# A change to a kernel

A Trainium2 kernel in raw Bass. Each change is traced through the code before it is run; then its result is given, and at the end why.

## The inputs

From the reference program:

~~~python
D_MODEL = 1024
BATCH = 1
SEQ = 256
DEPTH = 1
HEAD_DIM = 64
N_Q_HEADS = 8
N_KV_HEADS = 2
Q_PER_KV = N_Q_HEADS // N_KV_HEADS
ATTN_WIDTH = N_Q_HEADS * HEAD_DIM
KV_WIDTH = N_KV_HEADS * HEAD_DIM
WINDOW = 128
ATTN_BLOCK = WINDOW
ROPE_THETA = 10000.0
CONV_WIDTH = D_MODEL - ATTN_WIDTH
CONV_K = 3
IN_PROJ_WIDTH = ATTN_WIDTH + 2 * KV_WIDTH + 3 * CONV_WIDTH
SPLITS = (ATTN_WIDTH, ATTN_WIDTH + KV_WIDTH, ATTN_WIDTH + 2 * KV_WIDTH,
          ATTN_WIDTH + 2 * KV_WIDTH + CONV_WIDTH, ATTN_WIDTH + 2 * KV_WIDTH + 2 * CONV_WIDTH)
PEER_HEADS = 8
PEER_KEYS = 128
PEER_EXPERTS = PEER_KEYS * PEER_KEYS
PEER_TOPK = 16
PEER_QDIM = 256
PEER_HALF = PEER_QDIM // 2
PEER_CHUNK = 128
N_MOD = 6
EPS = 1e-6
NEG = -1e30
N_META = 16
S5_WIDTH = D_MODEL // 2
S5_GROUP = 16
S5_GROUPS = S5_WIDTH // S5_GROUP
S5_STATE = 64
DT_MIN = 1e-3
DT_MAX = 1e-1
M_HEADS = 4
M_DK = D_MODEL // 8
M_DV = D_MODEL // 4
M_QK_WIDTH = M_HEADS * M_DK
M_V_WIDTH = M_HEADS * M_DV
M_CHUNK = 64
def setup_inputs(seed=0):
    out = dict(first_inputs(seed))
    for name, value in second_inputs(seed + 1).items():
        if name != "x":
            out[name + "_2"] = value
    return out
def setup_inputs(seed=0):
    import zlib
    import numpy as np
    out = dict(_drawn_inputs(seed))
    spreads = {}
    factors = {'norm1_g': 6.857,
     'q_norm_g': 8.0,
     'k_norm_g': 8.0,
     'sinks': 64.0,
     'attn_out_g': 8.0,
     'conv_out_g': 8.0,
     'norm2_g': 8.0,
     'peer_wq': 3.906,
     'peer_subkeys': 3.933,
     'peer_u': 4.337,
     'peer_v': 3.873,
     'qk_conv_b_2': 8.0,
     's5_lambda_re_2': 64.0,
     's5_lambda_im_2': 58.248,
     's5_log_dt_2': 60.952,
     's5_b_re_2': 64.0,
     's5_b_im_2': 64.0,
     's5_c_re_2': 64.0,
     's5_c_im_2': 64.0,
     'm_norm_g_2': 7.803,
     'ln1_b_2': 2.681,
     'b_up_2': 4.607,
     'ln2_b_2': 2.759}
    for name, (base, spread) in spreads.items():
        noise = np.random.default_rng([zlib.crc32(name.encode()), seed]).standard_normal(out[name].shape)
        drawn = base * np.exp(spread * noise) if base else spread * noise
        out[name] = __import__('jax').numpy.asarray(drawn.astype(out[name].dtype))
    for name, factor in factors.items():
        out[name] = (out[name] * factor).astype(out[name].dtype)
    return out
~~~

## The kernel

This version passes the check below. Parts that the changes do not touch are left out, as marked.

~~~python
from contextlib import ExitStack
import math
import numpy as np
import concourse.bass as bass
from concourse import mybir
ALU = mybir.AluOpType
ACT = mybir.ActivationFunctionType
F32 = mybir.dt.float32
U32 = mybir.dt.uint32
I32 = mybir.dt.int32
X = mybir.AxisListType.X
P = 128
D = 1024
KD = D // P
SEQ = 256
TT = SEQ // P
META = 16
# ... lines 18 to 21 left out
AW = NQ * HD
QKW = (NQ + NKV) * HD
CW = D - AW
# ... lines 25 to 34 left out
FF = 4 * D
# ... lines 36 to 46 left out
NU = 5
NV = 7
ACC = 4
ROUTE = 2 * TOPK
EXPERTS = HEADS * TOPK
H2_BANK = (6, 0)
SUM_BANK = 2
WQB_AT = {2 * _i: _i for _i in range(8)}
# ... lines 55 to 61 stand in the diff
for _name, _w in PACK:
    PACK_AT[_name] = (PACK_W, PACK_W + _w)
    PACK_W += _w
U0, Q0, K0, V0, O0, IF0, GS0, GM0 = 0, 512, 1024, 1536, 2560, 3584, 3592, 4616
def plan():
    chunks, groups, lasts = [], [], []
    def add(name, w, c, n, k0=0, kt=KD, gs=(), last=None):
        chunks.append((name, w, k0, kt, c, n))
        groups.append(list(gs))
        lasts.append(last or (gs[-1] if gs else None))
    def ada(lo, hi, summed=True):
        for i in range(lo, hi):
# ... lines 74 to 80 stand in the diff
    conv(1, "cc")
    ada(5, 6)
    conv(2, "cu")
    ada(8, 9)
    conv(0, "cb")
    ada(9, 10)
    ada(6, 8, summed=False)
    add("out1", "w_out", 0, 512, gs=[("out1", 0)], last=("out1", 1))
    add("out1", "w_out", 512, 512, gs=[("out1", 2), ("ada", 6), ("ada", 7)], last=("out1", 3))
# ... lines 90 to 95 left out
    ada(10, 12)
# ... lines 97 to 99 left out
    for n in range(2):
        add("in2", "w_in_2", V0 + 512 * n, 512, gs=[("v2", 3 * n + t) for t in range(3)])
    for nm, c in (("o2", O0), ("gs", GS0), ("gm", GM0)):
        for n in range(2):
            add("in2", "w_in_2", c + 512 * n, 512, gs=[(nm, TT * n + t) for t in range(TT)])
    for n in range(2):
        add("glu", "s5_w_glu_2", D * n, D, kt=4, gs=[("glu", 4 * n + i) for i in range(4)])
# ... lines 107 to 112 left out
    for n in range(8):
        add("down", "w_down_2", 0, D, k0=4 * n, kt=4, gs=[])
# ... lines 115 to 121 left out
LAST_ADA = max(i for i, c in enumerate(CHUNKS) if c[0] == "ada")
# ... lines 123 to 126 left out
NARROW.update({("ada", _i): (0, 1) for _i in (10, 11)})
for _i in range(4):
    NARROW.update({("u0", _i): (6, 7), ("q20", _i): (6, 7), ("k20", _i): (0, 1)})
GROUP_BANK, GROUP_USE = {}, {}
_next, _uses = 0, [0] * 8
for _gs in GROUPS:
    for _g in _gs:
# ... lines 134 to 138 left out
        GROUP_BANK[_g], GROUP_USE[_g] = _bank, _uses[_bank]
        _uses[_bank] += 1
def build(nc, T, out):
    with ExitStack() as ctx:
        def sb(name, shape, dt=F32):
            return ctx.enter_context(nc.sbuf_tensor(name, shape, dt))
        def sem(name):
            return ctx.enter_context(nc.semaphore(name))
# ... lines 147 to 152 left out
        xres = sb("xres", [P, TT, D])
        featT = sb("featT", [P, KD, LEN])
        hbuf = sb("hbuf", [P, TT, D])
        modr = sb("modr", [P, 6 * D])
        wk = sb("work", [P, 8704])
        G = sb("gathered", [P, GW * D])
        vec = sb("vectors", [P, 4 * D])
        pack = sb("pack", [P, PACK_W])
        ident = sb("ident", [P, P])
        ones = sb("ones", [P, P])
# ... lines 163 to 165 left out
        quarter_rows = sb("quarter_rows", [P, P])
# ... lines 167 to 186 left out
        psum = ctx.enter_context(nc.psum_tensor("psum", [P, 8, 512], F32))
# ... lines 188 to 204 left out
        ada_part = vec[:, 2816:3840].rearrange("p (s n) -> p s n", s=2)
        rp = wk[:, 2304:3584].rearrange("p (n a b) -> p n a b", n=2, b=HD // 2)
        A1, A2, attn_g = vec[:, 0:D], vec[:, D:2 * D], vec[:, 2 * D:2 * D + AW]
        qg, kg = vec[:, 2560:2624], vec[:, 2624:2688]
        sinks = vec[:, 2688:2696]
        shift1, scale1, gate1, shift2, scale2, gate2 = (modr[:, D * i:D * (i + 1)] for i in range(6))
# ... lines 211 to 227 left out
        h2_rows = [psum[:, b:b + 2, :].rearrange("p b n -> p (b n)") for b in H2_BANK]
        diag = modr[:, 0:D].rearrange("p (s n) -> p s n", s=8)
        peer_out = modr[:, D:2 * D]
        ln0_g, ln0_b = vec[:, 0:D], vec[:, D:2 * D]
# ... lines 232 to 244 left out
        turn_a = modr[:, 4248:4792].rearrange("p (s i n) -> p s i n", s=2, i=SI)
        bdT = modr[:, 0:1024].rearrange("p (s q n) -> p s q n", s=2, q=4)
        cd = modr[:, 1024:2048].rearrange("p (s i n) -> p s i n", s=2, i=SI)
        qk_in = modr[:, 2048:4248].rearrange("p (m n) -> p m n", m=8)
        gyT = uT[:, :, META:LEN]
        row_a = modr[0:MH, 4792:5608].rearrange("p (s n) -> p s n", s=3)
        meta_part = modr[:, 5632:6144]
# ... lines 252 to 258 left out
        num_banks = [psum[:, b:b + 2, 0:DV + 1] for b in (6, 4)]
        QW = 4 * LEN
        s5t = [wk[:, QW * i:QW * (i + 1)].rearrange("p (i n) -> p i n", i=4) for i in range(8)]
        PT = wk[:, 0:3072].rearrange("p (b h n) -> p b h n", b=3, h=MH)
# ... lines 263 to 265 left out
        m_norm, ln1_g, ln1_b = vec[:, 0:D], vec[:, D:2 * D], vec[:, 2 * D:3 * D]
        ln2_g, ln2_b = modr[:, 0:D], modr[:, D:2 * D]
        fin = G[:, 0:2048].rearrange("p (t n) -> p t n", t=TT)
        ring_full = [sem(f"ring_full{i}") for i in range(RING + 1)]
        bank_full = [sem(f"bank_full{i}") for i in range(8)]
        bank_free = [sem(f"bank_free{i}") for i in range(8)]
        turned = sem("turned")
# ... lines 273 to 276 left out
        def flag(name):
            if name not in S_:
                S_[name] = sem(name)
            return S_[name]
        def group_wait(eng, name, i):
            g = (name, i)
            eng.wait_ge(bank_full[GROUP_BANK[g]], GROUP_USE[g] + 1)
        def bank_of(name, i):
            return psum[:, GROUP_BANK[(name, i)], :]
        def read_out(ins, name, i):
            ins.then_inc(bank_free[GROUP_BANK[(name, i)]], 1)
        block = ctx.enter_context(nc.Block())
        ss, sd, rs = (st[:, 2 * i:2 * i + 2] for i in range(3))
        qss, qrs = st[:, 12:32], st[:, 32:52]
        rmax, esink, den4 = st[:, 52:56], st[:, 56:60], st[:, 60:64]
        c_act = st[:, 64:72]
        eps_c, ln_eps_c = st[:, 72:73], st[:, 73:74]
        gcol = col2[:, 0:20]
        enm, dens, rden = col2[:, 20:28], col2[:, 28:36], col2[:, 36:44]
        hrs = col2[:, 44:52]
        hbn = wk[:, 7168:7216].rearrange("p (a s) -> p a s", s=6)
        hmv = wk[:, 7216:7232].rearrange("p (a s) -> p a s", s=2)
# ... lines 299 to 305 stand in the diff
        turns += [("css", 0, 0), ("ada", 9, 0), ("m", 0, 0), ("P", 1, 2), ("P", 1, 3)]
        turns += [("ada", 6, 0), ("ada", 7, 0)] + [("h2", 0, q) for q in range(2)]
        turns += [("sc", 0, 0), ("m", 1, 0), ("sc", 0, 1)]
        turns += [("h2", 1, q) for q in range(2)]
        for e in sorted(SCORE_AT):
            turns += [("sc", t, b) for b, t in SCORE_AT[e]]
        turns += [("ada", i, 0) for i in (10, 11)]
        turns += [("meta", 0, q) for q in range(2)]
        turns += [("h0", 0, q) for q in range(2)] + [("bd", c, 0) for c in range(2)]
        turns += [("h0", 1, q) for q in range(2)] + [("if", c, 0) for c in range(2)]
        turns += [("vm", n, 0) for n in range(2)]
        turns += [("ga", 0, 0)]
        for nm in ("hm", "mix", "hb"):
            turns += [(nm, t, q) for t in range(TT) for q in range(2)]
        turn_no = {u: n for n, u in enumerate(turns)}
        def turn_bank(*u):
            return psum[:, 4 + turn_no[u] % 2, :]
        def turn_wait(eng, *u):
            eng.wait_ge(turned, turn_no[u] + 1)
        def turn_read_wait(eng, *u):
            eng.wait_ge(turn_read, turn_no[u] + 1)
        def read_wait(eng, name, i):
            g = (name, i)
            eng.wait_ge(bank_free[GROUP_BANK[g]], GROUP_USE[g] + 1)
# ... lines 330 to 335 left out
        def rowvec(name, lo, hi):
            return T[name][lo:hi].partition_broadcast(P)
        @block.sync
        def _(sp):
            for c, (_, w, k0, kt, col, n) in enumerate(CHUNKS):
                b = BEFORE[c]
                if b in LAST_USE:
                    name, i = LAST_USE[b]
                    if name == "ada":
                        turn_wait(sp, "ada", i, 0)
                    else:
                        group_wait(sp, name, i)
                elif b is not None:
                    sp.wait_ge(flag("down_used"), b - (len(CHUNKS) - 8) + 1)
                dst = slots[SLOT[c]][:, 0:kt * n].rearrange("p (k n) -> p k n", k=kt)
                src = T[w].rearrange("(k p) n -> p k n", p=P)[:, k0:k0 + kt, col:col + n]
                sp.dma_start(dst, src).then_inc(ring_full[SLOT[c]], 16)
                if c == LAST_ADA + 3:
                    turn_read_wait(sp, "sc", TT - 1, 3)
                    group_wait(sp, "ada", 11)
                    for dst, name in ((ln0_g, "ln0_g_2"), (ln0_b, "ln0_b_2")):
# ... lines 357 to 368 stand in the diff
                sp.wait_ge(flag("fin_ready"), t + 1)
                sp.dma_start(out[t * P:(t + 1) * P, :], fin[:, t, :]).then_inc(flag("stored"), 16)
            sp.wait_ge(flag("stored"), 16 * TT)
        @block.gpsimd
        def _(pool):
            pool.memset(ident[:, :], 0.0)
            pool.memset(ones[:, :], 1.0)
            pool.memset(mask[:, :, :], 0.0)
            pool.memset(causal[:, :], 1.0)
            pool.memset(quarter_rows[:, :], 0.0)
# ... lines 379 to 385 left out
            pool.affine_select(out=ident[:, :], in_=ident[:, :], compare_op=ALU.not_equal, fill=1.0,
# ... lines 387 to 393 left out
            for j in range(4):
                pool.drain()
                pool.memset(quarter_rows[32 * j:32 * j + 1, :], 1.0)
            pool.drain()
            pool.tensor_tensor(meta_rows[:, :], ident[:, 0:META], ident[:, 32:32 + META], ALU.add)
            for j in (2, 3):
                pool.drain()
                pool.tensor_tensor(meta_rows[:, :], meta_rows[:, :], ident[:, 32 * j:32 * j + META],
# ... lines 402 to 406 left out
            def gather_u(e):
# ... lines 408 to 412 left out
                pool.indirect_dma_start(
                    u_rows[:, slot, :], None, T["peer_u"],
                    bass.IndirectOffsetOnAxis(ap=expert_idx[:, r % 2, k:k + 1], axis=0),
                ).then_inc(u_full[slot], 16)
            def gather_v(e):
# ... lines 418 to 422 left out
                if e == 3:
                    group_wait(pool, "out1", 1)
                pool.indirect_dma_start(
                    v_rows[:, slot, :], None, T["peer_v"],
# ... lines 427 to 436 left out
            pool.wait_ge(flag("in_bias2"), 64)
            v_bias = vec[:, 0:D].rearrange("p (h n) -> p h n", h=MH)
# ... lines 439 to 441 left out
            for i, (nm, dst) in enumerate((("o2", otok), ("gs", gs), ("gm", gm))):
                for j in range(2 * TT):
                    read_wait(pool, nm, j)
                pool.tensor_tensor(dst, dst, over(vec[:, D * (i + 1):D * (i + 2)], 1, TT),
                                   ALU.add).then_inc(flag("gate_biased"), 1)
            pool.drain()
            pool.dma_start(m_norm, rowvec("m_norm_g_2", 0, D)).then_inc(flag("in_ln1"), 16)
            pool.dma_start(ln1_g, rowvec("ln1_g_2", 0, D)).then_inc(flag("in_ln1"), 16)
            pool.dma_start(ln1_b, rowvec("ln1_b_2", 0, D)).then_inc(flag("in_ln1"), 16)
            pool.wait_ge(flag("glu_read"), 1)
            pool.dma_start(ln2_g, rowvec("ln2_g_2", 0, D)).then_inc(flag("in_ln2"), 16)
            pool.dma_start(ln2_b, rowvec("ln2_b_2", 0, D)).then_inc(flag("in_ln2"), 16)
        @block.tensor
        def _(pe):
            used = [0]
            def begin_turn(*u):
                if turn_no[u] >= 2:
                    pe.wait_ge(turn_read, turn_no[u] - 1)
                return turn_bank(*u)
            def transpose_tile(name, t, src, rows_=P, ready=None):
                for q in range(2):
                    bank = begin_turn(name, t, q)
                    if ready and q == 0:
                        pe.wait_ge(*ready)
                    for j in range(4):
                        k = 4 * q + j
                        last = pe.transpose(bank[:, j * rows_:(j + 1) * rows_],
                                            src[:, k * P:(k + 1) * P], ident[0:rows_, 0:rows_])
                    last.then_inc(turned, 1)
# ... lines 471 to 476 left out
            def group(name, i, lhs, rhs, kt, m, n, mid=None):
                bank, use = GROUP_BANK[(name, i)], GROUP_USE[(name, i)]
                if use:
                    pe.wait_ge(bank_free[bank], use)
                for k in range(kt):
                    last = pe.matmul(psum[0:m, bank, 0:n], lhs(k), rhs(k),
# ... lines 483 to 485 left out
                last.then_inc(bank_full[bank], 1)
# ... lines 487 to 489 left out
            def by_feature(name, i, w, m, lo, hi):
                group(name, i, lambda k: w[:, k, m * P:(m + 1) * P], lambda k: featT[:, k, lo:hi],
                      KD, P, hi - lo)
            def ada(i, w=None):
                w = next_chunk() if w is None else w
                bank = begin_turn("ada", i, 0)
                for j in range(4):
                    for c in range(2):
                        k = 2 * j + c
                        last = pe.matmul(bank[32 * j:32 * j + 32, :],
                                         c_act[:, k:k + 1].broadcast_to([P, 32]),
                                         w[:, k, :], start=(c == 0), stop=(c == 1))
                last.then_inc(turned, 1)
            def ada_sum(i):
                turn_read_wait(pe, "ada", i, 0)
# ... lines 505 to 518 stand in the diff
                    else:
                        transpose_tile(name, t, src[:, t, :], ready=(flag(ready), t + 1))
                for t in range(TT):
                    if t == 0:
                        tile(0)
                        if before:
                            pe.wait_ge(flag(before), 1)
                    turn_read_wait(pe, name, t, units - 1)
                    for j, (nm, index, n) in enumerate(products):
                        if t == 0:
                            w[j] = next_chunk()
                        by_token(nm, index(t), t, w[j], featT, n=n)
                        if t == 0 and j == 0:
                            tile(1)
            def two_chunks(nm):
                return [(nm, lambda t: t, 512), (nm, lambda t: TT + t, 512)]
            def first_chunk(name, ready, nm):
                w = next_chunk()
                transpose_tile(name, 0, hbuf[:, 0, :], ready=(flag(ready), 1))
                turn_read_wait(pe, name, 0, 1)
                for t in range(TT):
                    lo, hi = t * P, (t + 1) * P
                    for m in range(4):
                        bank, use = GROUP_BANK[(nm, m)], GROUP_USE[(nm, m)]
                        if t == 0:
                            pe.wait_ge(bank_free[bank], use)
                        for k in range(KD):
                            last = pe.matmul(psum[:, bank, lo:hi], w[:, k, m * P:(m + 1) * P],
                                             featT[:, k, lo:hi], start=(k == 0), stop=(k == KD - 1))
                        if t == 0 and m == 2:
                            transpose_tile(name, 1, hbuf[:, 1, :], ready=(flag(ready), 2))
                        if t:
# ... lines 551 to 557 stand in the diff
                for j in range(QPK):
                    last = pe.transpose(bank[:, j * P:(j + 1) * P],
                                        qkr[:, t, j * P:(j + 1) * P], ident[:, :])
                last.then_inc(turned, 1)
                bank = begin_turn("kT", t, 0)
                pe.transpose(bank[:, 0:P], qkr[:, t, AW:QKW], ident[:, :]).then_inc(turned, 1)
            def unit_scores(unit):
                t, s = unit // NKV, unit % NKV
# ... lines 566 to 568 left out
                turn_read_wait(pe, "kT", t, 0)
                for j in range(QPK):
                    last = pe.matmul(psum[:, 6 + j // 2, (j % 2) * 256:(j % 2) * 256 + nk],
# ... lines 572 to 574 left out
            def unit_turn(unit):
                t, s = unit // NKV, unit % NKV
                pe.wait_ge(flag("exp_done"), unit + 1)
                for b in range(t + 1):
                    bank = begin_turn("P", t, 2 * s + b)
                    for j in range(QPK):
                        last = pe.transpose(bank[:, j * P:(j + 1) * P],
                                            S[:, j, b * P:(b + 1) * P], ident[:, :])
                    last.then_inc(turned, 1)
            def unit_values(unit):
                t, s = unit // NKV, unit % NKV
                turn_read_wait(pe, "P", t, 2 * s + t)
                for j in range(QPK):
                    for b in range(t + 1):
                        last = pe.matmul(psum[:, 6, j * HD:(j + 1) * HD], pT[:, b, j, :],
# ... lines 590 to 594 left out
            ada(4)
# ... lines 596 to 599 left out
            ada_sum(4)
# ... lines 601 to 603 left out
            ada(5)
# ... lines 605 to 607 left out
            ada_sum(5)
# ... lines 609 to 616 left out
            ada(8)
            w = next_chunk()
            conv_in("cb", 0, w)
            ada_sum(8)
# ... lines 621 to 626 left out
            bank = begin_turn("css", 0, 0)
            pe.wait_ge(flag("conv_sq"), 1)
            for m in range(CT):
                last = pe.matmul(bank[:, 0:SEQ], ones[:, :], hp[:, m, 0:SEQ],
                                 start=(m == 0), stop=(m == CT - 1))
            last.then_inc(turned, 1)
            unit_scores(3)
            ada(9)
            ada_sum(9)
            def turn_attention(t):
                bank = begin_turn("m", t, 0)
                pe.wait_ge(flag("attn_normed"), t + 1)
                for j in range(4):
                    last = pe.transpose(bank[:, j * P:(j + 1) * P], attn[:, t, j * P:(j + 1) * P],
                                        ident[:, :])
                last.then_inc(turned, 1)
            def score_step(b, t):
                bank = begin_turn("sc", t, b)
                for j in range(4):
                    last = pe.matmul(bank[:, j * KEYS:(j + 1) * KEYS],
                                     qpT[:, t, 4 * b + j, :], skT[:, 4 * b + j, :],
                                     start=True, stop=True)
                last.then_inc(turned, 1)
# ... lines 650 to 653 left out
            turn_read_wait(pe, "m", 0, 0)
# ... lines 655 to 658 left out
            ada(6, ada_w[6])
            ada(7, ada_w[7])
            ada_sum(6)
            ada_sum(7)
            transpose_tile("h2", 0, hbuf[:, 0, :], ready=(flag("h2_ready"), 1))
            turn_read_wait(pe, "h2", 0, 1)
# ... lines 665 to 673 left out
            turn_read_wait(pe, "m", 1, 0)
# ... lines 675 to 682 left out
            transpose_tile("h2", 1, hbuf[:, 1, :], ready=(flag("h2_ready"), 2))
            turn_read_wait(pe, "h2", 1, 1)
            def sum_expert(e):
# ... lines 686 to 688 left out
                for half in range(2):
                    mm = pe.matmul(psum[:, SUM_BANK + half, :], diag[:, e % 8, :],
                                   v_rows[:, slot, 512 * half:512 * (half + 1)],
# ... lines 692 to 694 left out
            def tile_columns(nm, t):
                if t == 0:
                    in2_chunks[nm] = next_chunk()
                lo, hi = tile_range(t)
                for m in range(4):
                    by_feature(nm + str(t), m, in2_chunks[nm], m, lo, hi)
# ... lines 701 to 703 left out
            for e in range(EXPERTS):
# ... lines 705 to 717 left out
                if e in ADA_AT:
                    ada(ADA_AT[e])
                if e - 1 in ADA_AT:
                    ada_sum(ADA_AT[e - 1])
            pe.wait_ge(flag("sum_read"), 1)
            for e in range(EXPERTS):
                sum_expert(EXPERTS + e)
                if e == 40:
                    transpose_tile("meta", 0, xmeta, rows_=META, ready=(flag("meta_ready"), 1))
                    transpose_tile("h0", 0, hbuf[:, 0, :], ready=(flag("h0_ready"), 1))
                    turn_read_wait(pe, "h0", 0, 1)
# ... lines 729 to 739 left out
            for c in range(2):
                bank = begin_turn("bd", c, 0)
                for q in range(4):
                    last = pe.transpose(bank[:, q * P:(q + 1) * P], bd[:, c, q * P:(q + 1) * P],
                                        ident[:, :])
                last.then_inc(turned, 1)
            tile_columns("k2", 0)
            transpose_tile("h0", 1, hbuf[:, 1, :], ready=(flag("h0_ready"), 2))
            turn_read_wait(pe, "h0", 1, 1)
            def s5_in(q, i):
                if i == 0:
                    read_wait(pe, "u1", q)
                    if q == 0:
                        turn_read_wait(pe, "bd", 1, 0)
                    else:
                        pe.wait_ge(flag("y_read"), q - 1)
                for c in range(2):
# ... lines 757 to 759 left out
                    pe.matmul(psum[:, 6 + c, 0:LEN], bdT[32 * i:32 * i + 32, c, q, :],
                              uT[32 * i:32 * i + 32, q, :], start=True,
                              stop=True).then_inc(flag("bu_full"), 1)
            def s5_out(q):
# ... lines 764 to 766 left out
                for i in range(4):
                    for c in range(2):
                        last = pe.matmul(psum[32 * i:32 * i + 32, 6, 0:SEQ], cd[:, c, 4 * q + i, :],
# ... lines 770 to 780 left out
            for c in range(2):
                bank = begin_turn("if", c, 0)
                for k in range(KD):
                    last = pe.matmul(bank[0:MH, 0:LEN], w_if[:, k, MH * c:MH * (c + 1)], featT[:, k, :],
                                     start=(k == 0), stop=(k == KD - 1))
                last.then_inc(turned, 1)
            def meta_parts(n, w):
                bank = begin_turn("vm", n, 0)
                for c in range(2):
                    for j in range(4):
                        last = pe.matmul(bank[32 * j:32 * j + 32, :], featT[:, 2 * j + c, 0:32],
                                         w[:, 2 * j + c, :], start=(c == 0), stop=(c == 1))
                last.then_inc(turned, 1)
            def meta_sum(n):
                turn_read_wait(pe, "vm", n, 0)
# ... lines 796 to 831 left out
            bank = begin_turn("ga", 0, 0)
            pe.transpose(bank[0:META, 0:MH], row_b[:, 0, 0:META], ident[0:MH, 0:MH])
            for t in range(TT):
                lo = META + t * P
                pe.transpose(bank[:, MH * (1 + t):MH * (2 + t)], row_b[:, 0, lo:lo + P],
                             ident[0:MH, 0:MH])
                last = pe.transpose(bank[:, MH * (3 + t):MH * (4 + t)], row_b[:, 2, lo:lo + P],
                                    ident[0:MH, 0:MH])
            last.then_inc(turned, 1)
# ... lines 841 to 845 left out
            for h in range(MH):
                last = pe.matmul(psum[:, 6 + h // 2, (h % 2) * SEQ:(h % 2 + 1) * SEQ],
                                 ident[0:MH, h:h + 1].broadcast_to([MH, P]), row_b[:, 1, META:LEN],
# ... lines 849 to 858 left out
            for b in range(3):
                nr = META if b == 0 else P
                lo = 0 if b == 0 else META + (b - 1) * P
                for hh in range(2):
# ... lines 863 to 867 left out
                    for h in (2 * hh, 2 * hh + 1):
                        last = pe.matmul(psum[0:nr, 6 + n % 2, (h % 2) * SEQ + first:(h % 2 + 1) * SEQ],
                                         qkT[:, MH + h, lo:lo + nr], qkT[:, h, META + first:LEN],
# ... lines 871 to 878 left out
            def heads_pair(n):
# ... lines 880 to 882 left out
                elif n == 1:
                    turn_read_wait(pe, "ga", 0, 0)
# ... lines 885 to 899 left out
            tile_by_tile("hm", hm, "hm_ready", two_chunks("mo"))
            tile_by_tile("mix", gs, "mix_ready", two_chunks("wo"))
# ... lines 902 to 906 left out
            for n in range(8):
                w = next_chunk()
                pe.wait_ge(flag("ff_ready"), n + 1)
                for t in range(TT):
                    for half in range(2):
                        for k in range(4):
                            last = pe.matmul(psum[:, 4 + 2 * t + half, :],
                                             ffT[:, 4 * n + k, t * P:(t + 1) * P],
                                             w[:, k, 512 * half:512 * (half + 1)],
                                             start=(n == 0 and k == 0), stop=(n == 7 and k == 3))
                    if n == 7 and t == 0:
                        last.then_inc(flag("down_first"), 1)
                last.then_inc(flag("down_used"), 1)
        @block.scalar
        def _(act):
            def load(dst, src, name):
# ... lines 923 to 931 stand in the diff
            act.wait_ge(flag("in_pack"), 16)
            act.activation(c_act, pk("c"), ACT.Silu).then_inc(flag("c_act"), 1)
            def root(dst, src, n, eps, name):
                act.activation(dst, src, ACT.Sqrt, scale=1.0 / n, bias=eps).then_inc(flag(name), 1)
            def row_root(src, t, scratch, n, name):
                act.activation(scratch, src, ACT.Square, accum_out=ss[:, t:t + 1])
                act.drain()
                root(sd[:, t:t + 1], ss[:, t:t + 1], n, eps_c, name)
# ... lines 940 to 944 left out
            def read_ada(i):
                at = ADA_ORDER.index(i)
                if at >= 2:
                    group_wait(act, "ada", ADA_ORDER[at - 2])
                read_turn(ada_part[:, i % 2, :], turn_bank("ada", i, 0), "ada", i, 0)
            act.wait_ge(flag("in_x"), 16)
            act.wait_ge(flag("consts"), 1)
            for t in range(TT):
                row_root(xres[:, t, :], t, junk_a, D, "n1_sd")
# ... lines 954 to 960 stand in the diff
                    src = turn_bank(name, t, q)[:, 0:4 * width].rearrange("p (j n) -> p j n", j=4)
                    read_turn(featT[:, 4 * q:4 * q + 4, lo:lo + width], src, name, t, q)
            def read_group(dst, name, i, n=512, m=P, func=None, **kw):
                group_wait(act, name, i)
                src = bank_of(name, i)[0:m, 0:n]
                ins = act.activation(dst, src, func, **kw) if func else act.copy(dst, src)
                read_out(ins, name, i)
            for t in range(TT):
                to_features("h1", t, t * P)
            def read_heads(t):
                read_group(qkv[:, t, 0:AW], "q1", t)
                read_group(qkv[:, t, AW:768], "kv1", t, n=256)
            def head_roots(t):
                act.wait_ge(flag("qk_ss"), t + 1)
                at = slice(10 * t, 10 * t + 10)
# ... lines 976 to 984 left out
            load(modr[:, 2 * D:], rowvec("ada_b", 2 * D, 6 * D), "in_mod2")
            load(A2, rowvec("norm2_g", 0, D), "in_vec2")
            load(attn_g, rowvec("attn_out_g", 0, AW), "in_vec2")
            load(skT, T["subkeys"], "in_sk")
            load(w_if[:, :, :], T["w_if"], "in_if")
            load(b_if[:, :], T["b_if"], "in_if")
            load(s5_dt[:, :], T["log_dt"], "in_dt")
# ... lines 992 to 1029 left out
            def keep_rows(t):
                act.wait_ge(flag("h2_ready"), t + 1)
                act.copy(h2_rows[t], hbuf[:, t, :]).then_inc(flag("h2_kept"), 1)
# ... lines 1033 to 1042 left out
            row_root(xres[:, 0, :], 0, junk_n2, D, "n2_sd")
# ... lines 1044 to 1058 left out
            row_root(xres[:, 1, :], 1, junk_n2, D, "n2_sd")
# ... lines 1060 to 1065 left out
            def weigh_expert(e):
# ... lines 1067 to 1077 left out
                act.activation(diag[:, e % 8, :], ident[:, :], ACT.Copy,
# ... lines 1079 to 1084 left out
            def read_columns(nm, t, m):
                lo, hi = tile_range(t)
                if nm == "u":
                    dst = uT[:, m, lo:hi]
                else:
                    dst = qk_in[:, (0 if nm == "q2" else 4) + m, 3 + lo:3 + hi]
                at = 4 * ("u", "q2", "k2").index(nm) + m
                group_wait(act, nm + str(t), m)
                read_out(act.activation(dst, bank_of(nm + str(t), m)[:, 0:hi - lo], ACT.Identity,
                                        bias=pk("b_uqk")[:, at:at + 1]), nm + str(t), m)
            for e in range(EXPERTS):
# ... lines 1096 to 1098 left out
                if e - 1 in WQ_AT:
                    a = WQ_AT[e - 1]
                    group_wait(act, "wq", a)
                    src = bank_of("wq", a)[:, 0:SEQ].rearrange("p (t n) -> p t n", t=TT)
                    read_out(act.copy(qpT[:, :, a, :], src), "wq", a)
# ... lines 1104 to 1148 left out
            def s5_read(q, i):
                if q and i == 0:
                    act.wait_ge(flag("bu_taken"), q)
                for c in range(2):
                    act.wait_ge(flag("bu_full"), 8 * q + 2 * i + c + 1)
                    act.copy(s5t[6 + c][:, i, :], psum[:, 6 + c, 0:LEN]).then_inc(flag("bu_read"), 1)
# ... lines 1155 to 1169 left out
            def read_value(i):
                n, t = i // 3, i % 3
                m = META if t == 0 else P
                group_wait(act, "v2", i)
                src = bank_of("v2", i)[0:m, :].rearrange("p (h n) -> p h n", h=2)
                read_out(act.copy(vals_of[0:m, t, 2 * n:2 * n + 2, :], src), "v2", i)
            def read_meta_parts(n):
                if n:
                    group_wait(act, "v2", 3 * (n - 1))
# ... lines 1179 to 1193 left out
            turn_read_wait(act, "if", 1, 0)
# ... lines 1195 to 1240 left out
            def read_glu(z):
                for n in range(2):
                    for t in range(TT):
                        dst = (xres, tmp2)[z][:, t, 512 * n:512 * (n + 1)]
# ... lines 1245 to 1264 left out
        def _(dve):
            def tt(o, a, b, op):
                return dve.tensor_tensor(o, a, b, op)
# ... lines 1268 to 1271 left out
            def stt(o, a, s, b, op0=ALU.mult, op1=ALU.add):
                return dve.scalar_tensor_tensor(out=o, in0=a, scalar=s, in1=b, op0=op0, op1=op1)
            def reduced_rest(dst, k_f, quarter=0):
                stt(dst, k_f, -C2, dst)
                dve.drain()
                stt(dst, k_f, -C3, dst)
# ... lines 1278 to 1281 left out
            def reduce_angle(dst, ang, k_i, k_f, quarter=0):
# ... lines 1283 to 1286 left out
                stt(dst, k_f, -C1, ang)
                dve.drain()
                return reduced_rest(dst, k_f, quarter)
            def inverse_root(name, t, rows_=P):
                dve.wait_ge(flag(name + "_sd"), t + 1)
                dve.reciprocal(rs[0:rows_, t:t + 1], sd[0:rows_, t:t + 1])
# ... lines 1293 to 1296 left out
            dve.memset(hp[:, :, 0:2], 0.0)
            dve.drain()
            for t in range(TT):
                ts(rope_t[:, 2, t, :], inv_freq[:, :], st[:, 74 + t:75 + t])
            dve.drain()
            k_i = junk[:, 0:64].bitcast(I32).rearrange("p (t n) -> p t n", t=TT)
            reduce_angle(rope_t[:, 1, :, :], rope_t[:, 2, :, :], k_i, rope_t[:, 3, :, :])
            dve.drain()
            reduce_angle(rope_t[:, 0, :, :], rope_t[:, 2, :, :], k_i, rope_t[:, 3, :, :],
# ... lines 1306 to 1333 stand in the diff
                read_wait(dve, "q1", t)
                read_wait(dve, "kv1", t)
                at = slice(10 * t, 10 * t + 10)
                sq = junk[:, QKW * t:QKW * (t + 1)]
                tt(sq, qkv[:, t, 0:QKW], qkv[:, t, 0:QKW], ALU.mult)
                dve.drain()
                dve.tensor_reduce(qss[:, at], sq.rearrange("p (h d) -> p h d", d=HD), X, ALU.add)
                dve.drain().then_inc(flag("qk_ss"), 1)
# ... lines 1342 to 1359 left out
                for lo, at, op in ((0, 0, ALU.subtract), (32, 10, ALU.add)):
                    a, b = (rp[:, i, at:at + NQ, :].rearrange("p (s j) d -> p s j d", s=NKV)
                            for i in range(2))
                    tt(oq[:, :, :, lo:lo + 32], a, b, op)
                    tt(o[:, NQ:10, lo:lo + 32], rp[:, 0, at + NQ:at + 10, :],
                       rp[:, 1, at + NQ:at + 10, :], op)
                dve.drain().then_inc(flag("rope_done"), 1)
            def gate_convolution(m):
                read_wait(dve, "cc", m)
                group_wait(dve, "cu", m)
                sl = hp[:, m, 2:2 + SEQ]
                read_out(tt(sl, sl, bank_of("cu", m)[:, 0:SEQ], ALU.mult), "cu", m)
            def convolve():
# ... lines 1373 to 1375 left out
                for k in (1, 2):
                    dve.drain()
                    for m in range(CT):
                        stt(cy[:, m, :], hp[:, m, k:k + SEQ], w[:, k, m:m + 1], cy[:, m, :])
            def finish_convolution():
                dve.drain()
                for m in range(CT):
                    group_wait(dve, "cb", m)
                    read_out(tt(cy[:, m, :], cy[:, m, :], bank_of("cb", m)[:, 0:SEQ], ALU.mult), "cb", m)
# ... lines 1385 to 1387 left out
            def merge_convolution(t):
                if t == 0:
                    turn_read_wait(dve, "css", 0, 0)
                cols = slice(t * P, (t + 1) * P)
                dve.reciprocal(css[:, cols], css[:, cols])
                dve.drain()
                for m in range(CT):
                    last = stt(featT[:, CT + m, cols], cy[:, m, cols], pk("conv_g")[:, m:m + 1],
                               css[:, cols], ALU.mult, ALU.mult)
                last.then_inc(flag("conv_merged"), 1)
            def attention_norm(t):
# ... lines 1399 to 1401 left out
                stt(attn[:, t, :], attn[:, t, :], rs[:, t:t + 1], attn_g, ALU.mult,
                    ALU.mult).then_inc(flag("attn_normed"), 1)
            def unit_softmax(unit):
# ... lines 1405 to 1408 left out
                sp4 = psum[:, 6:8, :].rearrange("p b (j k) -> p (b j) k", j=2)[:, :, 0:nk]
                Sv = S[:, :, 0:nk]
                stt(Sv, sp4, HD ** -0.5, over(mk, 1, QPK))
# ... lines 1412 to 1426 left out
            def unit_out(unit):
# ... lines 1428 to 1430 left out
                tt(attn[:, t, 256 * s:256 * s + 256].rearrange("p (j d) -> p j d", j=QPK),
                   psum[:, 6, 0:256].rearrange("p (j d) -> p j d", j=QPK),
                   over(den4, 2, HD), ALU.mult).then_inc(flag("O_read"), 1)
                turn_read_wait(dve, "P", t, 2 * s + t)
            add_mod(4)
# ... lines 1436 to 1438 left out
            add_mod(5)
# ... lines 1440 to 1448 left out
            add_mod(8)
# ... lines 1450 to 1457 left out
            add_mod(9)
            dve.drain()
            stt(A2, scale2, 1.0, A2, ALU.add, ALU.mult)
            unit_divide(3)
            def residual(t, n):
                i = TT * n + t
                group_wait(dve, "out1", i)
                part = junk_x[:, n, :]
                read_out(tt(part, bank_of("out1", i), gate1[:, 512 * n:512 * (n + 1)], ALU.mult),
                         "out1", i)
                dve.drain()
                sl = xres[:, t, 512 * n:512 * (n + 1)]
                return tt(sl, sl, part, ALU.add)
# ... lines 1471 to 1475 left out
            stt(hbuf[:, 0, :], xres[:, 0, :], rs[:, 0:1], A2, ALU.mult, ALU.mult)
            add_mod(6)
            add_mod(7)
            dve.drain()
            tt(hbuf[:, 0, :], hbuf[:, 0, :], shift2, ALU.add).then_inc(flag("h2_ready"), 1)
            attention_norm(1)
            def route_piece(n, i):
                r = 0 if n < 2 else n - 1
                h0, h1 = (n, n + 1) if n < 2 else (0, 2)
                t, b = r // 4, r % 4
                heads, halves = range(h0, h1), range(2 * h0, 2 * h1)
                hs, cols = slice(h0, h1), slice(TOPK * h0, TOPK * h1)
                if i == 0:
                    turn_read_wait(dve, "sc", t, b)
# ... lines 1490 to 1503 left out
                elif i == 5:
# ... lines 1505 to 1507 left out
                    dve.tensor_copy(ids_f.rearrange("p h s k -> p (h s) k")[:, 2 * h0:2 * h1, :],
                                    ids_u[:, 2 * h0:2 * h1, :])
# ... lines 1510 to 1521 left out
                elif i == 10:
                    for h in heads:
                        dve.max_index(pos_u[:, h, 8:16], top[:, h, 8:16], cand[:, h, :])
                    dve.tensor_copy(rsm[:, h0:h1].unsqueeze(2), top[:, hs, 0:1])
                elif i == 11:
                    tt(top[:, hs, :], top[:, hs, :], over(rsm[:, h0:h1], 2, TOPK),
# ... lines 1528 to 1533 left out
                elif i in (13, 16):
                    oh = onehot.rearrange("p (n a) -> p n a", a=TOPK)[:, cols, :]
                    tt(oh, over(ab_f[:, (i - 13) // 3, cols], 2, TOPK),
                       over(iota16[:, :], 1, TOPK * (h1 - h0)), ALU.is_equal)
# ... lines 1538 to 1543 left out
                elif i == 19:
                    stt(expert_idx[:, r % 2, cols], pick[:, 0, cols], float(KEYS),
# ... lines 1546 to 1550 left out
                elif i == 21:
                    tt(expert_gate[:, r % 2, cols].rearrange("p (h k) -> p h k", k=TOPK), top[:, hs, :],
                       over(rsm[:, 2 + h0:2 + h1], 2, TOPK), ALU.mult).then_inc(flag("gate_ready"), 1)
# ... lines 1554 to 1594 left out
            def read_sum(t):
                summed_wait(dve, t)
                for half in range(2):
                    sl = slice(512 * half, 512 * (half + 1))
# ... lines 1599 to 1606 left out
            def first_tile_input(i):
# ... lines 1608 to 1628 left out
                elif i == 7:
                    stt(xmeta, xmeta, rs[0:META, 1:2], ln0_b[0:META, :]).then_inc(flag("meta_ready"), 1)
                elif i == 8:
                    stt(hbuf[:, 0, :], hbuf[:, 0, :], rs[:, 0:1], ln0_b).then_inc(flag("h0_ready"), 1)
# ... lines 1633 to 1821 left out
            def s5_y(q):
                dve.wait_ge(flag("y_full"), q + 1)
                stt(gyT[:, q, :], gyT[:, q, :], pk("s5_d")[:, q:q + 1],
                    psum[:, 6, 0:SEQ]).then_inc(flag("y_read"), 1)
# ... lines 1826 to 1865 left out
            for b in range(3):
                nr, lo = (META, 0) if b == 0 else (P, (b - 1) * P)
# ... lines 1868 to 1878 left out
            for b in (1, 2):
                sl = PT[:, b, :, (b - 1) * P:b * P]
# ... lines 1881 to 1883 left out
            for b in range(3):
                nr, lo = (META, 0) if b == 0 else (P, (b - 1) * P)
                for hh in range(2):
# ... lines 1887 to 1889 left out
                    stt(dst, src, DK ** -0.5, dst, ALU.mult, ALU.mult).then_inc(flag("st_read"), 1)
# ... lines 1891 to 1937 left out
            for t in range(TT):
                for n in range(2):
                    i = TT * n + t
                    sl = slice(512 * n, 512 * (n + 1))
                    group_wait(dve, "mo", i)
# ... lines 1943 to 1946 left out
            def residual(src, t, half):
                sl = slice(512 * half, 512 * (half + 1))
# ... lines 1949 to 1952 left out
            for t in range(TT):
                for n in range(2):
                    i = TT * n + t
                    group_wait(dve, "wo", i)
# ... lines 1957 to 1959 left out
            for n in range(8):
# ... lines 1961 to 1963 left out
                sl = ffT[:, 4 * n:4 * n + 4, :]
                tt(sl, sl, sl, ALU.mult).then_inc(flag("ff_ready"), 1)
# ... lines 1966 to 1972 left out
def kernel(**inputs):
# ... lines 1974 to 2013 left out
    arrays, T = {}, {}
    for n, a in host.items():
        a = np.ascontiguousarray(a)
        arrays[f"in_{n}_dram"] = a
        T[n] = nc.dram_tensor(f"in_{n}_dram", a.shape, mybir.dt.from_np(a.dtype),
# ... lines 2019 to 2023 left out
~~~

## The check

Each version is built for the chip and then run in the instruction-level simulator with its race detector on. The run must end, and the outputs must be finite and agree with the reference within bounds. A version can fail by a data race, a semaphore race, a deadlock, NaN or inf, wrong values, a read of memory that it has not written, or a refusal by the build. The simulator fills memory that was never written with NaN and refuses most reads of bytes that still belong to an earlier tile. The race detector takes semaphore waits and drains, with what follows from them, as order. Queue order serves between TensorE's matmuls and transposes, except in the row-tile case below; on another engine it does not order a compute instruction's write after an earlier compute instruction's read, whatever the distance. It also counts as data races, when nothing orders them, two engines on one PSUM bank and 32-partition quadrant, reads included; two matmuls from different row tiles of one tiling mode into one bank and quadrant; and two Pool instructions in which different Q7 cores both read or both write the same 16 partitions, the cores being counted from each operand's start partition. A wait on an engine's compute instruction covers its earlier compute instructions. Most reads of SBUF or PSUM bytes last written under another tensor's name are refused, padding included.

## Change 1, to the kernel above

~~~diff
--- before.py
+++ after.py
@@ -55,7 +55,7 @@
 WQ_AT = {17: 8, 20: 9, 23: 10, 26: 11, 36: 12, 39: 13, 42: 14, 45: 15}
 SCORE_AT = {15: [(0, 1), (1, 1)], 28: [(2, 0), (2, 1)], 47: [(3, 0), (3, 1)]}
 ADA_AT = {52: 10, 56: 11}
-ADA_ORDER = (0, 1, 2, 3, 4, 5, 8, 9, 6, 7, 10, 11)
+ADA_ORDER = (2, 3, 0, 1, 4, 5, 8, 9, 6, 7, 10, 11)
 PACK = [("c", KD), ("conv_w", 3 * CT), ("conv_g", CT), ("b_uqk", 12), ("qk_w", 32), ("qk_b", 8),
         ("lam_re", SI), ("lam_im", SI), ("s5_d", 4), ("b_up", FF // P)]
 PACK_AT, PACK_W = {}, 0
@@ -74,7 +74,8 @@
             add("ada", "ada_w", 512 * i, 512, gs=[("ada", i)] if summed else [], last=("ada", i))
     def conv(j, nm):
         add("in1", "w_in", 768 + 512 * j, 512, gs=[(nm, m) for m in range(4)])
-    ada(0, 4)
+    ada(2, 4)
+    ada(0, 2)
     add("in1", "w_in", 0, 512, gs=[("q1", t) for t in range(TT)])
     add("in1", "w_in", 512, 256, gs=[("kv1", t) for t in range(TT)])
     ada(4, 5)
@@ -299,7 +300,7 @@
         css = wk[:, 3584:3840]
         lr, th, thk, thc, mag, cosv, sinv, lbr, lbi, fr, fi, n2, ta, tb, ts_ = (
             s5c[:, i, :] for i in range(15))
-        turns = [("ada", i, 0) for i in range(4)]
+        turns = [("ada", i, 0) for i in ADA_ORDER[:4]]
         turns += [("h1", t, q) for t in range(TT) for q in range(2)]
         turns += [("ada", 4, 0), ("qT", 0, 0), ("kT", 0, 0), ("ada", 5, 0), ("P", 0, 0)]
         turns += [("qT", 1, 0), ("kT", 1, 0), ("P", 0, 2), ("ada", 8, 0), ("P", 1, 0), ("P", 1, 1)]
@@ -357,12 +358,9 @@
                         sp.dma_start(dst, rowvec(name, 0, D)).then_inc(flag("in_ln0"), 16)
                     sp.dma_start(xmeta, T["meta_tokens_2"]).then_inc(flag("in_ln0"), 16)
                     sp.dma_start(bc_raw, T["s5_bc"]).then_inc(flag("in_bc"), 16)
-                    for i, lo in ((2, GS0), (3, GM0)):
-                        sp.dma_start(vec[:, D * i:D * (i + 1)], rowvec("b_in_2", lo, lo + D)).then_inc(
-                            flag("in_bias2"), 16)
                 if c == LAST_ADA + 4:
                     sp.wait_ge(flag("h0_ready"), TT)
-                    for i, lo in ((0, V0), (1, O0)):
+                    for i, lo in ((0, V0), (1, O0), (2, GS0), (3, GM0)):
                         sp.dma_start(vec[:, D * i:D * (i + 1)], rowvec("b_in_2", lo, lo + D)).then_inc(
                             flag("in_bias2"), 16)
             for t in range(TT):
@@ -505,14 +503,31 @@
                 group("ada", i, lambda k: quarter_rows[:, :], lambda k: ada_part[:, i % 2, :], 1, P, 512)
             pe.wait_ge(flag("c_act"), 1)
             pe.wait_ge(flag("consts"), 1)
+            def ada_bias(i):
+                pe.matmul(bank_of("ada", i), ones[0:1, :], modr[0:1, 512 * i:512 * (i + 1)],
+                          start=True, stop=False)
+            def ada_sum_on_bias(i):
+                turn_read_wait(pe, "ada", i, 0)
+                pe.matmul(bank_of("ada", i), quarter_rows[:, :], ada_part[:, i % 2, :], start=False,
+                          stop=True).then_inc(bank_full[GROUP_BANK[("ada", i)]], 1)
+            ada(2)
+            pe.wait_ge(flag("in_mod"), 32)
+            for half in range(2):
+                last = pe.matmul(psum[:, 6 + half, :], ones[0:1, :], A1[0:1, 512 * half:512 * (half + 1)],
+                                 start=True, stop=True)
+            last.then_inc(flag("gain_full"), 1)
+            for i in ADA_ORDER[:4]:
+                ada_bias(i)
+            ada(3)
+            ada_sum_on_bias(2)
             ada(0)
-            for i in range(1, 4):
-                ada(i)
-                ada_sum(i - 1)
-            ada_sum(3)
+            ada_sum_on_bias(3)
+            ada(1)
+            ada_sum_on_bias(0)
+            ada_sum_on_bias(1)
             def tile_by_tile(name, src, ready, products, turn=None, before=None):
                 w = {}
-                units = 1 if turn else 2
+                units = 2
                 def tile(t):
                     if turn:
                         turn(t)
@@ -551,7 +566,16 @@
                             last.then_inc(bank_full[bank], 1)
                     if t == 0:
                         turn_read_wait(pe, name, 1, 1)
-            tile_by_tile("h1", hbuf, "h1_ready", [("q1", lambda t: t, 512), ("kv1", lambda t: t, 256)])
+            def turn_h1(t):
+                for q in range(2):
+                    bank = begin_turn("h1", t, q)
+                    pe.wait_ge(flag("h1_ready"), TT * q + t + 1)
+                    for j in range(4):
+                        k = 4 * q + j
+                        last = pe.transpose(bank[:, j * P:(j + 1) * P], hbuf[:, t, k * P:(k + 1) * P],
+                                            ident[:, :])
+                    last.then_inc(turned, 1)
+            tile_by_tile("h1", hbuf, "h1_ready", turn=turn_h1, products=[("q1", lambda t: t, 512), ("kv1", lambda t: t, 256)])
             def turn_rotated(t):
                 pe.wait_ge(flag("rope_done"), t + 1)
                 bank = begin_turn("qT", t, 0)
@@ -923,9 +947,9 @@
                 act.dma_start(dst, src).then_inc(flag(name), 16)
             load(pack[:, :], T["pack"], "in_pack")
             load(xres[:, :, :], T["x"].rearrange("(t p) n -> p t n", p=P), "in_x")
-            load(modr[:, 0:2 * D], rowvec("ada_b", 0, 2 * D), "in_mod")
+            load(modr[0:1, 0:2 * D], T["ada_b"][0:2 * D].partition_broadcast(1), "in_mod")
             load(pos_i[:, :], T["positions"], "in_pos")
-            load(A1, rowvec("norm1_g", 0, D), "in_n1")
+            load(A1[0:1, :], T["norm1_g"][0:D].partition_broadcast(1), "in_mod")
             load(qg, rowvec("q_norm_g", 0, HD), "in_vec")
             load(kg, rowvec("k_norm_g", 0, HD), "in_vec")
             load(sinks, rowvec("sinks", 0, NQ), "in_vec")
@@ -954,7 +978,7 @@
             act.wait_ge(flag("rope_reduced"), 1)
             act.activation(rope_t[:, 0:2, :, :], rope_t[:, 0:2, :, :], ACT.Sin).then_inc(
                 flag("rope_tab"), 1)
-            for i in range(4):
+            for i in ADA_ORDER[:4]:
                 read_ada(i)
             def to_features(name, t, lo, width=P):
                 for q in range(2):
@@ -1306,28 +1330,35 @@
                          quarter=1).then_inc(flag("rope_reduced"), 1)
             def add_mod(i):
                 group_wait(dve, "ada", i)
-                if i == 0:
-                    dve.wait_ge(flag("in_mod"), 16)
                 if i == 4:
                     dve.wait_ge(flag("in_mod2"), 16)
                 sl = modr[:, 512 * i:512 * (i + 1)]
                 read_out(tt(sl, sl, bank_of("ada", i), ALU.add), "ada", i)
             for t in range(TT):
                 inverse_root("n1", t)
-            dve.wait_ge(flag("in_n1"), 16)
-            for i in range(4):
-                add_mod(i)
-                if i >= 2:
-                    dve.drain()
-                    sl = slice(512 * (i - 2), 512 * (i - 1))
-                    stt(A1[:, sl], scale1[:, sl], 1.0, A1[:, sl], ALU.add, ALU.mult)
+            dve.wait_ge(flag("gain_full"), 1)
+            dve.tensor_copy(A1, psum[:, 6:8, :].rearrange("p b n -> p (b n)"))
             dve.drain()
+            for half in range(2):
+                sl = slice(512 * half, 512 * (half + 1))
+                group_wait(dve, "ada", 2 + half)
+                read_out(stt(A1[:, sl], bank_of("ada", 2 + half), 1.0, A1[:, sl], ALU.add, ALU.mult),
+                         "ada", 2 + half)
+                dve.drain()
+                for t in range(TT):
+                    stt(hbuf[:, t, sl], xres[:, t, sl], rs[:, t:t + 1], A1[:, sl], ALU.mult, ALU.mult)
+            for half in range(2):
+                sl = slice(512 * half, 512 * (half + 1))
+                group_wait(dve, "ada", half)
+                dve.drain()
+                tt(hbuf[:, 0, sl], hbuf[:, 0, sl], bank_of("ada", half), ALU.add).then_inc(
+                    flag("h1_ready"), 1)
+                read_out(tt(hbuf[:, 1, sl], hbuf[:, 1, sl], bank_of("ada", half), ALU.add), "ada", half)
+                dve.drain().then_inc(flag("h1_ready"), 1)
             def modulated(t, gain, shift, name):
                 stt(hbuf[:, t, :], xres[:, t, :], rs[:, t:t + 1], gain, ALU.mult, ALU.mult)
                 dve.drain()
                 tt(hbuf[:, t, :], hbuf[:, t, :], shift, ALU.add).then_inc(flag(name), 1)
-            for t in range(TT):
-                modulated(t, A1, shift1, "h1_ready")
             dve.wait_ge(flag("in_vec"), 16 * 3)
             dve.wait_ge(flag("rope_tab"), 1)
             for t in range(TT):
~~~

### Trace

1. The hunks in order:
   - `ADA_ORDER` starts 2, 3, 0, 1.
   - `plan()` queues `ada_w` chunks 2, 3, 0, 1.
   - The first four turns follow the same order.
   - The GS0 and GM0 loads into `vec[:, 2D:4D]` move from `LAST_ADA + 3` to `LAST_ADA + 4`.
   - PE gets `ada_bias`, `ada_sum_on_bias` and a gain broadcast into banks 6 and 7; `units` becomes 2.
   - `turn_h1` waits for `h1_ready` per half.
   - The ACT loads shrink to row 0 of `modr` and `A1`, both on `in_mod`.
   - ACT reads turns in the new order.
   - DVE builds `A1` and `hbuf` in halves straight from PSUM.

2. Do chunk, turn and slot order agree? Chunks are 2, 3, 0, 1. PE calls `ada(2)`, `ada(3)`, `ada(0)`, `ada(1)`, each taking `next_chunk()`. Turn numbers are 0, 1, 2, 3 on banks 4, 5, 4, 5, and ACT reads in that order. `ada_part[:, i % 2]` gives slots 0, 1, 0, 1. `read_ada(0)` has `at` = 2 and waits for group 2, the previous user of slot 0; `read_ada(1)` waits for group 3. Later, `read_ada(4)` waits for group 0 and `read_ada(5)` for group 1. All match.

3. Can the start deadlock? PE runs `ada(2)`, waits for `in_mod` 32, runs gain and biases, then `ada(3)`. `ada_sum_on_bias(2)` needs turn 0 read. ACT reaches that read after `rope_reduced`, which DVE raises before its `gain_full` wait. `ada(0)` needs `turn_read` 1. Sum 3 needs turn 1 read, and `ada(1)` needs `turn_read` 2. Sum 0 needs ACT's read of turn 2, which needs group 2, already summed. Sum 1 needs group 3, also summed. There is no cycle.

4. Does `in_mod` reach 32, and is either DMA partial at that point? Two loads of 16 use that name, so 32 is the full total of both. The removed `in_n1` has no remaining printed waiter, and `add_mod(4)` keeps its `in_mod2` wait.

5. Are the operands written? `modr[0:1, 0:1024*2]` and `A1[0:1, :]` come from DMA, and `ones` is under `consts`. The matmuls have K=1, M=128, N=512 fp32, one bank each. Columns 512i for i up to 3 end at 2048, exactly the loaded width. Other rows of `modr[:, 0:2D]` stay unwritten, but the only printed readers of `shift1` and `scale1` were removed. Later `diag` and `peer_out` use those columns as their own storage.

6. Does the accumulation survive? The bias uses `start=True, stop=False` and fills 512 columns on all four quadrants; the sum uses `start=False` on the same region. Between them PE writes only banks 4 and 5 and sums other groups. The Trainium skill's PSUM page says a write without `first_mm` adds where the bit is set, and it is set on all columns. The first four groups need distinct unused banks. The allocator body is left out; `ada_bias` has no free wait, so this rests on a rotation over at least four banks, which the turns on 4 and 5 and scores on 6 and 7 suggest.

7. Is the bias to sum pair a row-tile conflict? The bias lies in row tile 0 with K=1, while the sum has K=128 over the full array, also starting at row 0. They are not two different row tiles of one mode, and matmuls complete in program order by the TensorE page. Closed, though this is the least usual pair.

8. Banks 6 and 7: DVE's `tensor_copy(A1, ...)` waits for `gain_full`, attached to the second matmul, which covers the first. It also puts the copy over row 0 of `A1` after PE's read and the DMA. The next PE writer is `unit_scores(0)`. Its own waits are partly left out, but `turn_rotated` waits for `rope_done`, which DVE raises on a later drain. That orders the copy before it.

9. DVE data order: `rs` is written, then comes the copy of `A1`, then a drain. Half 0 waits for group 2 and computes `(bank + 1) * A1`, followed by a drain and two `stt` into `hbuf` columns 0 to 511. Half 1 touches `A1` columns 512 to 1023, which were drained after the copy. Before the first add there is another `group_wait` and `dve.drain()`. Groups 0 and 1 hold the shift halves. The formula equals x·rs·(1+scale)·g + shift. Each instruction has one PSUM input and writes SBUF.

10. Are free counts right? Each group gets one `read_out`. For groups 0 and 1 it sits on the `hbuf[:, 1]` add; the earlier `hbuf[:, 0]` add reads the same bank but is covered as an earlier DVE instruction. Next users of the banks wait for at least 1. A PE write for `q1` then follows DVE's last read.

11. `h1_ready` run by hand: half 0 tile 0 gives 1, tile 1 drain gives 2, half 1 tile 0 gives 3, tile 1 drain gives 4. `turn_h1` waits for `TT * q + t + 1`: (t0,q0) 1, (t0,q1) 3, (t1,q0) 2, (t1,q1) 4. Every wait matches its half. PE reading columns 0 to 511 beside DVE adding columns 512 to 1023 is disjoint. All increments are DVE's and are ordered.

12. Does `units = 2` ask for a missing turn? Names with `(name, t, 1)` include h1, hm, mix and hb. The single-unit `m` turns are handled by explicit code. For h1, the wait on unit 1 comes after both transposes of tile 0, and ACT's `to_features` reads in t, q order. `tile(1)` is issued after the first product, with turns 6 and 7 needing `turn_read` 5 and 6, which are h1 tile 0's reads. It proceeds.

13. Moved bias loads: the total on `in_bias2` stays 4 × 16 = 64, and `pool.wait_ge(flag("in_bias2"), 64)` needs all. They now follow `h0_ready` as well as the earlier SP waits for `sc` and ada 11, so old readers of `attn_g` and `ada_part` stay ordered. `ln0_g` over `A1` still follows waits far downstream of the early PE and DVE reads.

14. No fault is found. The riskiest new access is the bias matmul opening four banks before their sums. It is closed by `start=False` on the sum, queue order on PE, and the `bank_full` increment on the sum alone. The residual doubt is the left-out allocator. The forecast is a pass.

Verdict before the run: it passes the check (chance of passing: 83 in 100).

### Result

The version passed the check. It also gave the right result on a Trainium2 chip.

## Why change 1 passed

A near version was refused by the build:

~~~text
AssertionError: scalar_tensor_tensor: in0 and in1 cannot both be in PSUM; an instruction reads at most one non-scalar input from PSUM (copy one to SBUF first)
  line 2051, in kernel: build(nc, T, out)
  line 1288, in build: @block.vector
  line 1344, in _: read_out(stt(A1[:, sl], bank_of("ada", 2 + half), 1.0, gain_row[:, sl], ALU.add, ALU.mult),
  line 1297, in stt: return dve.scalar_tensor_tensor(out=o, in0=a, scalar=s, in1=b, op0=op0, op1=op1)
~~~

From that version to this one:

~~~diff
--- before.py
+++ after.py
@@ -1338,9 +1338,10 @@
                 inverse_root("n1", t)
             dve.wait_ge(flag("gain_full"), 1)
-            gain_row = psum[:, 6:8, :].rearrange("p b n -> p (b n)")
+            dve.tensor_copy(A1, psum[:, 6:8, :].rearrange("p b n -> p (b n)"))
+            dve.drain()
             for half in range(2):
                 sl = slice(512 * half, 512 * (half + 1))
                 group_wait(dve, "ada", 2 + half)
-                read_out(stt(A1[:, sl], bank_of("ada", 2 + half), 1.0, gain_row[:, sl], ALU.add, ALU.mult),
+                read_out(stt(A1[:, sl], bank_of("ada", 2 + half), 1.0, A1[:, sl], ALU.add, ALU.mult),
                          "ada", 2 + half)
                 dve.drain()
~~~

It could most easily have broken where the gain, broadcast by TensorE into banks 6 and 7, meets the scale in its group bank. Both are then in PSUM. `dve.tensor_copy(A1, psum[:, 6:8, :].rearrange("p b n -> p (b n)"))` first moves the gain to SBUF. The `stt` then reads `bank_of("ada", 2 + half)` as its one PSUM tensor and `A1[:, sl]` from SBUF. `dve.wait_ge(flag("gain_full"), 1)` holds the copy until both broadcasts are done, and the new `dve.drain()` orders it before the read.

The near version passed `gain_row[:, sl]`, a view of PSUM, as second input beside the scale bank. The build refused exactly that `stt`: "in0 and in1 cannot both be in PSUM". The deciding rule comes from the message: one non-scalar PSUM input per instruction. The Trainium skill's page on PSUM agrees and says that a VectorE instruction given two reads the second as zeros without an error. By that page the near version would have lost the gain on a chip; not run. The version with the copy passed in the simulator and, separately, on the chip.

The trace in hindsight. The forecast was right. Step 9 decided it by checking PSUM inputs, though its words "Each instruction has one PSUM input" are false: the copy, the scale `stt` and the shift adds have one, while the `stt` into `hbuf` has none. Step 6 says "PE writes only banks 4 and 5 and sums other groups"; after `ada_bias(2)` it also writes the biases of groups 3, 0 and 1 into their banks. Step 6 guessed distinct group banks from a left-out allocator, and steps 8 and 10 lean on left-out waits and bank uses. The pass settles that these gave no fault here. The other counts, `h1_ready` 1, 3, 2, 4 and `in_bias2` 64 among them, hold on recount.

To carry over. When a change makes a VectorE instruction read matmul results straight from PSUM, check where its other tensor input lies: at most one may be in PSUM, and a copy to SBUF needs a drain or wait before it is read.
